# A change to a kernel

A Trainium2 kernel in raw Bass. Each change is traced through the code before it is run; then its result is given, and at the end why.

## The inputs

From the reference program:

~~~python
D_MODEL = 1024
BATCH = 1
SEQ = 256
DEPTH = 2
CHUNK = 64
Q_BLOCK = 128
CONV_DIM = D_MODEL // 2
CONV_WIDTH = 3
HG_HEADS = 4
HG_DK = 128
HG_DV = (D_MODEL // 2) // HG_HEADS
HG_FDIM = HG_HEADS * HG_DK
HG_WIDTH = HG_HEADS * HG_DV
SB_HEADS = 16
SB_HEAD_DIM = D_MODEL // SB_HEADS
SB_WIDTH = SB_HEADS * SB_HEAD_DIM
D_FF = 4 * D_MODEL
N_EVEN = (DEPTH + 1) // 2
N_ODD = DEPTH // 2
AB_IN = 3 * CONV_DIM + 2 * HG_FDIM + 2 * HG_WIDTH
AB_MIX = CONV_DIM + HG_WIDTH
AB_SPLITS = [CONV_DIM, 2 * CONV_DIM, 3 * CONV_DIM,
             3 * CONV_DIM + HG_FDIM, 3 * CONV_DIM + 2 * HG_FDIM,
             3 * CONV_DIM + 2 * HG_FDIM + HG_WIDTH]
EPS = 1e-6
SSM_GROUP = 16
N_GROUPS = D_MODEL // SSM_GROUP
SSM_STATE = 64
N_HEADS = 16
HEAD_DIM = D_MODEL // N_HEADS
ATTN_DIM = N_HEADS * HEAD_DIM
D_FF_2 = 4 * D_MODEL
N_A_LAYERS = DEPTH // 2
N_B_LAYERS = DEPTH - N_A_LAYERS
RMS_EPS = 1e-6
DT_MIN = 1e-3
DT_MAX = 1e-1
_drawn_inputs = setup_inputs
def setup_inputs(seed=0):
    out = dict(first_inputs(seed))
    for name, value in second_inputs(seed + 1).items():
        if name != "x":
            out[name + "_2"] = value
    return out
def setup_inputs(seed=0):
    import zlib
    import numpy as np
    out = dict(_drawn_inputs(seed))
    spreads = {}
    factors = {'norm_mix': 4.422,
     'norm_mlp': 20.273,
     'hg_norm': 64.0,
     'lb_logits': 6.332,
     'q_norm': 200.0,
     'k_norm': 200.0,
     'mix_norm_2': 60.011,
     'ssm_log_dt_2': 27.096,
     'ssm_a_re_2': 64.0,
     'ssm_a_im_2': 24.896,
     'ssm_b_re_2': 36.504,
     'ssm_b_im_2': 34.632,
     'ssm_c_re_2': 35.336,
     'ssm_c_im_2': 35.848,
     'kv_norm_2': 57.532,
     'mlp_norm_2': 31.239,
     'w_qkv': 5.119,
     'w_out_c': 5.06,
     'b_f_2': 7.678}
    for name, (base, spread) in spreads.items():
        noise = np.random.default_rng([zlib.crc32(name.encode()), seed]).standard_normal(out[name].shape)
        drawn = base * np.exp(spread * noise) if base else spread * noise
        out[name] = __import__('jax').numpy.asarray(drawn.astype(out[name].dtype))
    for name, factor in factors.items():
        out[name] = (out[name] * factor).astype(out[name].dtype)
    return out
~~~

## The kernel

This version passes the check below. Parts that the changes do not touch are left out, as marked.

~~~python
from contextlib import ExitStack
import numpy as np
import concourse.bass as bass
from concourse import mybir
F32 = mybir.dt.float32
F32R = mybir.dt.float32r
I32 = mybir.dt.int32
ALU = mybir.AluOpType
ACT = mybir.ActivationFunctionType
AX = mybir.AxisListType
P = 128
D = 1024
S = 256
KT = D // P
FF = 4 * D
CW = 2 * P
NB = S // P
EPS = 1e-6
UNITS = 6 * D // P
START_GROUPS = 4
ADA_COLS = 7 * 512 + P
MLP_CHUNKS = FF // CW
HG_HEADS = 4
HEADS = 16
HD = D // HEADS
ARENA = 24576
# ... lines 27 to 37 left out
PARAM_COLS = [("c", KT), ("ada_b", 2 * UNITS), ("norm_mix", 2 * KT), ("norm_mlp", 2 * KT), ("lb", 12),
              ("hg_norm", 4), ("conv_w", 12), ("q_norm", 1), ("k_norm", 1), ("mix_norm_2", 2 * KT),
              ("mlp_norm_2", 2 * KT), ("kv_norm_2", KT), ("final_norm_2", KT), ("ssm_d", KT), ("b_f", 1)]
Q_IN, Q_V0, Q_OUT0, Q_MLP0 = 0, 12, 14, 18
Q_QK, Q_V1, Q_OUT1, Q_MLP1 = 50, 58, 62, 66
# ... lines 43 to 48 stand in the diff
        self.sem = ctx.enter_context(nc.semaphore(name))
        self.name, self.table, self.n = name, table, 0
    def mark(self, *key):
        self.n += 1
        self.table[(self.name,) + key] = self.n
        return self.sem, 1
    def at(self, *key):
        return self.sem, self.table.get((self.name,) + key, 1)
    def last(self):
        return self.sem, self.n
# ... lines 59 to 64 left out
def write(nc, p, out, table):
    ctx = ExitStack()
    with ctx:
        pe, vec, act, pool, sp = nc.tensor, nc.vector, nc.scalar, nc.gpsimd, nc.sync
        def sb(name, shape, dt=F32):
            return ctx.enter_context(nc.sbuf_tensor(name, shape, dt))
# ... lines 71 to 79 left out
        stage = [sb(f"w_stage{s}", [P, 2048]) for s in range(2)]
        whi = [sb(f"w_hi{s}", [P, 2048], F32R) for s in range(2)]
        wlo = [sb(f"w_lo{s}", [P, 2048], F32R) for s in range(2)]
        ada = sb("ada_stage", [P, 4, KT * P])
        ada_rows = sb("ada_rows", [P, 4, P])
        cpad = sb("c_padded", [P, KT, 32])
        mod = sb("mod", [P, 2 * UNITS])
        ident = sb("ident", [P, P])
# ... lines 88 to 93 stand in the diff
        jt = sb("rotate", [P, P])
        rstd = sb("rstd", [P, S])
        gain = sb("gain", [P, KT])
        small = sb("small", [P, 64])
        arena = sb("arena", [P, ARENA])
# ... lines 99 to 104 left out
        PS = ctx.enter_context(nc.psum_tensor("PS", [P, 4096], F32))
        act_y = act_a
        par = {}
# ... lines 108 to 111 left out
        def bank(b, n=512):
            return PS[:, b * 512:b * 512 + n]
# ... lines 114 to 122 left out
        par_here, par2_here, x_here = sem("params_here"), sem("params2_here"), sem("x_here")
# ... lines 124 to 126 left out
        pool_step = signal("gpsimd_step")
        w_lo = signal("w_lo_ready")
        vec_mod = signal("modulation_ready")
        vec_norm = signal("vector_norm_step")
        vec_out = signal("vector_evacuated")
        vec_mlp = signal("vector_mlp_step")
        vec_mix = signal("vector_mixer_step")
# ... lines 134 to 136 left out
        act_out = signal("scalar_evacuated")
        act_mlp = signal("scalar_mlp_step")
        act_mix = signal("scalar_mixer_step")
        w_used = signal("w_used")
        ada_read = signal("ada_stage_read")
# ... lines 142 to 144 left out
        pe_mix = signal("tensor_mixer_step")
        sgn, nsgn = small[:, 40:41], small[:, 41:42]
        u0, vt0 = carve(24 * S, NB * 512)
        u0 = u0.rearrange("p (m t) -> p m t", m=24)
        vt0 = vt0.rearrange("p (b n) -> p b n", b=NB)
# ... lines 150 to 155 left out
        vt2 = vt2.rearrange("p (b n) -> p b n", b=NB)
        squares0 = arena[:, 0:KT * S].rearrange("p (k t) -> p k t", k=KT)
        masks = [arena[:, ARENA - 1024 + n * P:ARENA - 1024 + (n + 1) * P] for n in range(8)]
        adaf = ada[:].rearrange("p s n -> p (s n)")
        squares_ssm = adaf[:, 2048:4096].rearrange("p (k t) -> p k t", k=KT)
# ... lines 161 to 166 stand in the diff
            pool.memset(eps[:], EPS)
            pool.memset(one[:], 1.0)
            pool.memset(halfpi[:], float(np.pi / 2)).then_inc(*pool_step.mark())
            pool.wait_ge(*pool_step.last())
            pool.affine_select(out=ident[:], in_=ident[:], compare_op=ALU.not_equal, fill=1.0, base=0,
# ... lines 172 to 174 left out
            pool.wait_ge(*pool_step.last())
            pool.affine_select(out=jt[:], in_=jt[:], compare_op=ALU.not_equal, fill=1.0, base=64,
                               pattern=[[-1, P]], channel_multiplier=1).then_inc(*pool_step.mark())
            pool.wait_ge(*pool_step.last())
            pool.memset(blk[0:64, 0:64], 1.0 / HD).then_inc(*pool_step.mark())
            pool.wait_ge(*pool_step.last())
            pool.memset(blk[64:128, 64:128], 1.0 / HD).then_inc(*consts.mark())
            pool.wait_ge(*consts.last())
# ... lines 183 to 202 left out
            pool.tensor_copy(masks[7], ident[:]).then_inc(*pool_step.mark("masks"))
# ... lines 204 to 211 left out
        def sync_group(g):
            for kh in range(2):
# ... lines 214 to 221 left out
                sp.dma_start(t.rearrange("p (a n) -> p a n", a=4), src).then_inc(here, 16)
        def pe_group(g, row_bank=7):
            if g >= START_GROUPS + 1:
                pe.wait_ge(*ada_row.at(g - 1))
            for kh in range(2):
                t, here, n = ada_slot(g, kh)
                t = t.rearrange("p (a k n) -> p a k n", a=4, k=4)
                pe.wait_ge(here, 16 * n)
                for k in range(4):
                    for a in range(4):
                        m = pe.matmul(PS[32 * a:32 * a + 32, row_bank * 512:row_bank * 512 + P],
                                      cpad[:, 4 * kh + k, :], t[:, a, k, :], start=kh == 0 and k == 0,
                                      stop=kh == 1 and k == 3, skip_group_check=True, tile_position=(0, 32 * a))
                m.then_inc(*ada_read.mark(2 * (g - START_GROUPS) + kh))
        def act_rows(g, row_bank=7):
            act.wait_ge(*ada_read.at(2 * (g - START_GROUPS) + 1))
# ... lines 238 to 250 stand in the diff
            vec.scalar_tensor_tensor(gain[:], scale_cols, 1.0, g, ALU.add, ALU.mult).then_inc(
                *vec_norm.mark(j, "gain"))
            vec.wait_ge(*vec_norm.last())
        def act_prep(q):
            s = q % 2
            act.wait_ge(w_here[s], 16 * (q // 2 + 1))
            if q >= 2:
                act.wait_ge(*w_used.at(q - 2))
            for h in range(2):
                c = slice(h * 1024, (h + 1) * 1024)
                act.activation(whi[s][:, c], stage[s][:, c], ACT.Copy).then_inc(*w_hi.mark(q, h))
        def vec_prep(q):
            s = q % 2
            for h in range(2):
                c = slice(h * 1024, (h + 1) * 1024)
                vec.wait_ge(*w_hi.at(q, h))
                vec.tensor_tensor(wlo[s][:, c], stage[s][:, c], whi[s][:, c].bitcast(F32),
                                  ALU.subtract).then_inc(*w_lo.mark(q, h))
        def pe_up(q, o_of, token_major=False, wide=False, lo_of=None, norm=None, free=False):
            s = q % 2
            wh = whi[s][:].rearrange("p (k n) -> p k n", k=KT)
            wl = wlo[s][:].rearrange("p (k n) -> p k n", k=KT)
            h_hi, h_lo = (hh_wide, hl_wide) if wide else (hh, hl)
            pe.wait_ge(*w_lo.at(q, 0))
            for t in range(2):
                o, c = o_of(t), slice(t * P, (t + 1) * P)
                for k in range(KT):
                    if t == 0 and k == KT // 2:
                        pe.wait_ge(*w_lo.at(q, 1))
                    if t == 0 and lo_of is not None:
                        pe.wait_ge(*lo_of(k))
                    for n, (w, a) in enumerate(((wh, h_hi), (wh, h_lo), (wl, h_hi))):
                        first, last = k == 0 and n == 0, k == KT - 1 and n == 2
                        if token_major:
                            m = pe.matmul(o, a[:, k, c], w[:, k, :], start=first, stop=last)
                        else:
                            m = pe.matmul(o, w[:, k, c], a[:, k, :], start=first, stop=last)
                    if t == 1 and free and k < KT - 1:
                        m.then_inc(*h_free.mark(q, k))
                if t == 1:
                    m.then_inc(*w_used.mark(q))
                if norm is not None:
                    (pe_strips, pe_sum)[t](norm)
        def half_bank(q):
            return lambda t: PS[:, q % 2 * 512 + t * S:q % 2 * 512 + (t + 1) * S]
        def pe_gemm(q0, n, evacuated, token_major=False, lo_of=None, norm=None, after=None, free=False):
            for i in range(n):
                q = q0 + i
                if i >= 2:
                    pe.wait_ge(*evacuated(q - 2))
                pe_up(q, half_bank(q), token_major, lo_of=lo_of if i == 0 else None,
                      norm=norm if i == 0 else None, free=free and i == n - 1)
                if after is not None and i in after:
                    after[i]()
        def act_copies(q0, n, dst, token_major=False, scale=None, before_last=None):
            for i in range(n):
                q = q0 + i
                act_prep(q + 1)
                if i == n - 1 and before_last is not None:
                    before_last()
                act.wait_ge(*w_used.at(q))
                if scale is not None:
                    for b in range(NB):
                        m = act.activation(dst[:, b, i * CW:(i + 1) * CW], bank(q % 2)[:, b * S:(b + 1) * S],
                                           ACT.Copy, scale=scale[:, b:b + 1])
                else:
                    o = dst[:, :, i * CW:(i + 1) * CW] if token_major else dst[:, 2 * i:2 * i + 2, :]
                    m = act.activation(o, bank(q % 2).rearrange("p (a t) -> p a t", a=2), ACT.Copy)
                m.then_inc(*act_out.mark(q))
        def vec_scaled(q0, n, dst, scale=None, before=None, after=None):
# ... lines 321 to 360 left out
        def added(j, q0):
            return lambda q: vec_norm.at(j, "x", 2 * (q - q0) + 1)
        def preps(prep, q0, n):
            for q in range(q0, q0 + n):
                prep(q + 1)
# ... lines 366 to 448 left out
        def pe_mlp(l, j, groups=None, between=None):
# ... lines 450 to 461 left out
            def down(q, c):
# ... lines 463 to 465 left out
                pe.wait_ge(*vec_mlp.at(l, c, "lo"))
                for kk in range(2):
                    pe.wait_ge(*w_lo.at(q, kk))
                    a_h, a_l = ah[:, kk * S:(kk + 1) * S], al[:, kk * S:(kk + 1) * S]
                    for n in range(KT):
                        cc = slice(n * P, (n + 1) * P)
                        for i, (w, a) in enumerate(((wh, a_h), (wh, a_l), (wl, a_h))):
                            m = pe.matmul(PS[:, n * S:(n + 1) * S], w[:, kk, cc], a,
                                          start=c == 0 and kk == 0 and n % 2 == 0 and i == 0, stop=False,
                                          skip_group_check=True)
                m.then_inc(*w_used.mark(q))
            if l < 2:
                pe.wait_ge(*vec_norm.at(j, "shift lo"))
            up(q0, 0)
            for c in range(MLP_CHUNKS):
# ... lines 481 to 491 stand in the diff
            q0 = MLP_AT[l]
            def square(c):
                act.wait_ge(*vec_mlp.at(l, c, "evacuated"))
                if l < 2:
# ... lines 496 to 499 left out
                    act.wait_ge(*act_mlp.last())
                act.activation(act_a[:], act_a[:], ACT.Square).then_inc(*act_mlp.mark(l, c, "squared"))
            def split(c, q_before):
                act.wait_ge(*w_used.at(q_before))
                act.wait_ge(*act_mlp.at(l, c, "squared"))
                act.activation(ah[:], act_a[:], ACT.Copy).then_inc(*act_mlp.mark(l, c, "hi"))
# ... lines 506 to 509 left out
            for c in range(MLP_CHUNKS - 1):
                q = q0 + 2 * c + 1
                split(c, q - 1)
# ... lines 513 to 526 stand in the diff
            def evacuate(q, c):
                vec.wait_ge(*w_used.at(q))
                if c:
                    vec.wait_ge(*vec_mlp.at(l, c - 1, "lo"))
# ... lines 531 to 537 left out
            def split(c):
                vec.wait_ge(*act_mlp.at(l, c, "hi"))
                vec.tensor_tensor(al[:], act_a[:], ah[:].bitcast(F32), ALU.subtract).then_inc(
# ... lines 541 to 556 left out
        def vec_mlp_end(l, j, gate, g=None):
            vec.wait_ge(*w_used.at(MLP_AT[l] + 2 * MLP_CHUNKS - 1))
            for n in range(KT + 2):
                if n < KT:
                    vec.scalar_tensor_tensor(x[:, n, :], PS[:, n * S:(n + 1) * S],
                                             gate[:, n:n + 1] if gate is not None else one[:],
                                             x[:, n, :], ALU.mult, ALU.add).then_inc(*vec_norm.mark(j, "x", n))
                if n >= 2 and g is not None:
                    vec_tile_lo(j, n - 2, g)
        def act_mlp_end(j, g):
            for k in range(KT):
# ... lines 568 to 575 stand in the diff
        sc0h = sc0.rearrange("p (h t) -> p h t", h=HG_HEADS)
        sc1h = sc1[:, 0:512].rearrange("p (h t) -> p h t", h=HG_HEADS)
        hqf = u0[:, 12:16, :].rearrange("p h t -> p (h t)")
        hg_ex = small[:, 28:40]
# ... lines 580 to 651 stand in the diff
            lb, oml, tmp, ex = small[:, 16:20], small[:, 20:24], small[:, 24:28], hg_ex
            vec.tensor_tensor(tmp, lg[:, 0:4], lg[:, 4:8], ALU.max).then_inc(*vec_mix.mark())
# ... lines 654 to 661 stand in the diff
            settle()
            vec.tensor_tensor(tmp, tmp, ex[:, 8:12], ALU.add).then_inc(*vec_mix.mark())
            settle()
            vec.reciprocal(tmp, tmp).then_inc(*vec_mix.mark())
# ... lines 666 to 679 stand in the diff
                for b, dst in ((0, sc0h[:, :, 0:P]), (1, sc1h)):
# ... lines 681 to 688 stand in the diff
                def seg(t):
                    return t.rearrange("p (n a c) -> p n a c", a=2, c=c)
                left_total = seg(pre)[:, :, 0, c - 1:c].to_broadcast([P, n, c])
                right_total = seg(pre)[:, :, 1, c - 1:c].to_broadcast([P, n, c])
                settle()
                if lev >= 2:
                    vec.wait_ge(*pe_mix.at("hgrn scores", lev - 2))
                vec.tensor_tensor(seg(q_)[:, :, 1, :], seg(hqf)[:, :, 1, :], seg(pre)[:, :, 1, :],
# ... lines 697 to 745 stand in the diff
                                  ALU.subtract).then_inc(*vec_mix.mark("hgrn lo", m))
        def qkv_bank(i, t):
# ... lines 748 to 754 stand in the diff
                if i >= 2:
                    pe.wait_ge(*act_out.at(q - 2))
                width = S + 2 if i < 8 else S
# ... lines 758 to 768 stand in the diff
                if i == 0:
                    act_part(2)
                    act_root(2)
                if i == 7:
                    for k in range(KT):
                        act.wait_ge(*vec_norm.at(2, "normed", k))
                        act_wait_free(q, k)
                        act.activation(hh[:, k, :], xn[:, k, :], ACT.Identity, bias=shift[:, k:k + 1]).then_inc(
                            *act_norm.mark(2, "hi in full", k))
                if i < 8:
                    act.wait_ge(*vec_out.at(q))
                    for t in range(2):
                        o = qk1[:, 2 * i + t, :]
                        m = act.activation(o, o, ACT.Identity, bias=shift_out(i)[:, t:t + 1])
                else:
# ... lines 784 to 791 stand in the diff
                vec_prep(q + 1)
                if i == 0:
                    vec_rstd(2)
                if i == 7:
                    for k in range(KT):
                        vec.wait_ge(*act_norm.at(2, "hi in full", k))
                        vec.scalar_tensor_tensor(hl[:, k, :], xn[:, k, :], shift[:, k:k + 1],
                                                 hh[:, k, :].bitcast(F32), ALU.add, ALU.subtract).then_inc(
                            *vec_norm.mark(2, "lo in full", k))
                if i < 8:
                    vec.wait_ge(*w_used.at(q))
# ... lines 803 to 810 left out
        def pe_attend_out(name, h, w_s0, w_s1, vt):
# ... lines 812 to 814 left out
            pe.matmul(o[:, P:S], vt[:, 1, h * HD:(h + 1) * HD], w_s1, start=False, stop=True,
                      skip_group_check=True).then_inc(*pe_mix.mark(name, "out", h))
# ... lines 817 to 844 left out
        def pe_stick(side):
# ... lines 846 to 1265 left out
            def settle():
                vec.wait_ge(*vec_mix.last())
# ... lines 1268 to 1391 left out
            def settle():
                vec.wait_ge(*vec_mix.last())
# ... lines 1394 to 1519 left out
        def act_first_modulated():
            act.wait_ge(*vec_norm.at(0, "gain"))
            for t in range(KT):
                act.activation(hh[:, t, :], xa[:, t, :], ACT.Identity, bias=mod[:, t:t + 1],
                               scale=gain[:, t:t + 1]).then_inc(*act_norm.mark(0, "hi", t))
# ... lines 1525 to 1535 left out
        def vec_first_modulated():
            for t in range(KT):
                vec.tensor_scalar(squares0[:, t, :], xa[:, t, :], gain[:, t:t + 1], mod[:, t:t + 1],
                                  ALU.mult, ALU.add).then_inc(*vec_norm.mark(0, "modulated", t))
            for t in range(KT):
                vec.wait_ge(*vec_norm.at(0, "modulated", t))
                vec.wait_ge(*act_norm.at(0, "hi", t))
                vec.tensor_tensor(hl[:, t, :], squares0[:, t, :], hh[:, t, :].bitcast(F32),
                                  ALU.subtract).then_inc(*vec_norm.mark(0, "lo", t // 2 * 2))
        gate1, gate2 = mod[:, 16:24], mod[:, 40:48]
        gate1b, gate2b = mod[:, UNITS + 16:UNITS + 24], mod[:, UNITS + 40:UNITS + 48]
        SHIFTS = {1: mod[:, 24:32], 2: mod[:, UNITS:UNITS + 8], 3: mod[:, UNITS + 24:UNITS + 32]}
        NORMS = {1: gain, 2: gain, 3: gain,
                 4: par["mix_norm_2"][:, 0:KT], 5: par["mlp_norm_2"][:, 0:KT],
                 6: par["kv_norm_2"], 7: par["mlp_norm_2"][:, KT:2 * KT],
                 8: par["final_norm_2"], 9: par["mix_norm_2"][:, KT:2 * KT]}
# ... lines 1552 to 1564 stand in the diff
                    sync_weights(g // 2)
            for q in range(2, TOTAL):
                sync_weights(q)
                for g in groups.get(q, ()):
# ... lines 1569 to 1574 stand in the diff
            pool_states_to_outputs()
            pool_ssm_toeplitz()
            pool_gates()
            pool_fox()
        def scalar_program():
            act.dma_start(ptile[:, KT:], p["params"][:, KT:]).then_inc(par2_here, 16)
            act.dma_start(x[:], p["x"]).then_inc(x_here, 16)
            act.wait_ge(par_here, 16)
            act.activation(small[:, 8:16], par["c"], ACT.Sigmoid).then_inc(*act_mix.mark("c"))
            act.wait_ge(par2_here, 16)
# ... lines 1585 to 1607 stand in the diff
            act_mlp_program(1, 3, between=act_ssm_taps)
            act.wait_ge(*pool_step.at("toeplitz"))
# ... lines 1610 to 1633 left out
        def vector_program():
# ... lines 1635 to 1637 left out
            vec.wait_ge(par_here, 16)
            vec.wait_ge(*act_mix.at("c"))
            vec.wait_ge(*vec_mod.last())
# ... lines 1641 to 1665 stand in the diff
            vec_mlp_program(1, 3, between=vec_ssm_taps)
            vec.wait_ge(*pool_step.at("toeplitz"))
            vec_mlp_end(1, 4, gate2b)
# ... lines 1669 to 1684 left out
        def tensor_program():
            pe.wait_ge(*consts.at())
            pe_first_norm()
            pe.wait_ge(*vec_mod.at("c"))
            for g in range(START_GROUPS):
                pe_group(g, 2 + g)
# ... lines 1691 to 1703 stand in the diff
            pe_ssm()
            pe_gemm(Q_GLU, 8, vec_out.at, free=True)
            pe_mlp(2, 5)
            pe_gemm(Q_K2, 4, vec_out.at, lo_of=lo_of(6), norm=6, after={1: pe_gates})
# ... lines 1708 to 1727 left out
def cols(v):
    v = np.asarray(v)
    return v.reshape(-1, P).T
def layout(i):
# ... lines 1732 to 1749 left out
    both = lambda v: np.tile(v, 2)[:, None]
    pv = {"c": cols(g["c"]), "ada_b": cols(g["ada_b"]), "norm_mix": cols(g["norm_mix"]),
# ... lines 1752 to 1755 left out
          "ssm_d": cols(g["ssm_d_2"]), "b_f": np.tile(g["b_f_2"], P // HEADS)[:, None]}
# ... lines 1757 to 1778 left out
~~~

## The check

Each version is built for the chip and then run in the instruction-level simulator with its race detector on. The run must end, and the outputs must be finite and agree with the reference within bounds. A version can fail by a data race, a semaphore race, a deadlock, NaN or inf, wrong values, a read of memory that it has not written, or a refusal by the build. The simulator fills memory that was never written with NaN and refuses most reads of bytes that still belong to an earlier tile.

## Change 1, to the kernel above

~~~diff
--- before.py
+++ after.py
@@ -43,6 +43,7 @@
 Q_GLU, Q_MLP2 = 98, 106
 Q_K2, Q_V2, Q_Q2, Q_OUT2, Q_MLP3 = 138, 142, 146, 150, 154
 TOTAL = 186
+FIRST = (8, 9, 6, 7, 12, 13, 2, 3, 4, 5, 0, 1, 10, 11)
 MLP_AT = (Q_MLP0, Q_MLP1, Q_MLP2, Q_MLP3)
 class Signal:
     def __init__(self, nc, ctx, table, name):
@@ -88,6 +89,7 @@
         ones = sb("ones", [P, P])
         ones_h = sb("ones_h", [P, P])
         blk = sb("ones_blk", [P, P])
+        eps16 = sb("eps_16th", [P, 1])
         eps = sb("eps", [P, 1])
         one = sb("one", [P, 1])
         halfpi = sb("halfpi", [P, 1])
@@ -161,6 +163,7 @@
         def pool_constants():
             pool.memset(ident[:], 0.0)
             pool.memset(blk[:], 0.0)
+            pool.memset(eps16[:], EPS / 16)
             pool.memset(jt[:], 0.0)
             pool.memset(ones[:], 1.0 / D)
             pool.memset(ones_h[:], 1.0 / P)
@@ -238,13 +241,13 @@
             if g >= 4:
                 act.wait_ge(*ada_col.at(g - 4))
             act.activation(ada_rows[:, g % 4, :], bank(row_bank, P), ACT.Copy).then_inc(*ada_row.mark(g))
-        def pe_columns(g):
+        def pe_columns(g, at=ADA_COLS):
             pe.wait_ge(*ada_row.at(g))
-            pe.matmul(PS[:, ADA_COLS + 4 * g:ADA_COLS + 4 * g + 4], ada_rows[:, g % 4, :], ident[:, 0:97:32],
+            pe.matmul(PS[:, at + 4 * g:at + 4 * g + 4], ada_rows[:, g % 4, :], ident[:, 0:97:32],
                       start=True, stop=True, skip_group_check=True).then_inc(*ada_col.mark(g))
-        def vec_mod_add(a0, a1):
+        def vec_mod_add(a0, a1, at=ADA_COLS):
             vec.wait_ge(*ada_col.at(a1 // 4 - 1))
-            vec.tensor_tensor(mod[:, a0:a1], PS[:, ADA_COLS + a0:ADA_COLS + a1], par["ada_b"][:, a0:a1],
+            vec.tensor_tensor(mod[:, a0:a1], PS[:, at + a0:at + a1], par["ada_b"][:, a0:a1],
                               ALU.add).then_inc(*vec_mod.mark(a1))
             vec.wait_ge(*vec_mod.last())
         def vec_gain(j, g, scale_cols):
@@ -481,11 +484,13 @@
                 if c + 1 < MLP_CHUNKS:
                     up(q0 + 2 * c + 1, c + 1)
                 down(q0 + 2 * c + 2 if c + 1 < MLP_CHUNKS else q0 + 2 * c + 1, c)
-                if groups is not None and 1 <= c <= 12:
+                if groups is not None and c:
                     if c % 2:
-                        pe_group(groups + (c - 1) // 2)
-                    else:
-                        pe_columns(groups + (c - 1) // 2)
+                        pe_group(groups + c // 2)
+                    if c % 2 == 0:
+                        pe_columns(groups + c // 2 - 1)
+                    if c == MLP_CHUNKS - 1:
+                        pe_columns(groups + c // 2)
                 if between is not None and c == 7:
                     between()
         def act_mlp_program(l, j, groups=None, between=None):
@@ -513,14 +518,16 @@
                 act_prep(q + 1)
                 square(c + 1)
                 act_prep(q + 2)
-                if groups is not None and c % 2 and c <= 11:
-                    act_rows(groups + (c - 1) // 2)
+                if groups is not None and c % 2:
+                    act_rows(groups + c // 2)
                 if between is not None and c == 7:
                     between()
             q = q0 + 2 * MLP_CHUNKS - 1
             split(MLP_CHUNKS - 1, q - 1)
             if q + 1 < TOTAL:
                 act_prep(q + 1)
+            if groups is not None:
+                act_rows(groups + MLP_CHUNKS // 2 - 1)
         def vec_mlp_program(l, j, between=None):
             q0 = MLP_AT[l]
             a2 = act_a[:].rearrange("p (a t) -> p a t", a=2)
@@ -568,8 +575,8 @@
                 act_tile_hi(j, k, g)
                 act_tile_square(j, k)
         HG0 = 24 * S + NB * 512
-        pre, suf, ql, kl, kk_, sc0, sc1, y_, t1, ql2, kl2, p_, cv = [
-            arena[:, HG0 + n * 1024:HG0 + (n + 1) * 1024] for n in range(13)]
+        pre, suf, ql, kl, kk_, sc0, sc1, y_, t1, ql2, kl2, p_, cv, t0 = [
+            arena[:, HG0 + n * 1024:HG0 + (n + 1) * 1024] for n in range(14)]
         a_b, a_c, a_h, hq, hf, hg = (u0[:, 4 * n:4 * n + 4, :] for n in range(6))
         def heads(t):
             return t.rearrange("p (h t) -> p h t", h=HG_HEADS)
@@ -580,72 +587,112 @@
         hg_keys = [(ql, kl), (ql2, kl2)]
         def score_bank(lev):
             return 4 if lev < 0 else 2 + 2 * (lev % 2)
-        def pe_hgrn(groups):
-            def block_scores(lev, key, query):
-                for b in range(NB):
-                    for h in range(HG_HEADS):
-                        cols = slice(h * S + b * P, h * S + (b + 1) * P)
-                        o = (score_bank(lev) + b) * 512 + h * P
-                        m = pe.matmul(PS[:, o:o + P], key[:, cols], query[:, cols], start=True, stop=True)
-                m.then_inc(*pe_mix.mark("hgrn scores", lev))
-            pe.wait_ge(*vec_mix.at("hgrn keys"))
-            block_scores(-1, kk_, hqf)
-            for lev in range(7):
-                if lev:
-                    pe_columns(groups + lev - 1)
-                pe_group(groups + lev)
-                q_, k_ = hg_keys[lev % 2]
+        def pool_hgrn():
+            for h in range(2):
+                pool.wait_ge(*ada_read.at(h - 2))
+            for t in (ql, kl, ql2, kl2, sc0):
+                pool.memset(t, 0.0)
+            pool.memset(sc1[:, 0:512], 0.0)
+            pool.memset(suf, 1.0).then_inc(*pool_step.mark("hgrn cleared"))
+        def pe_hgrn_level(lev):
+            if lev < 0:
+                pe.wait_ge(*vec_mix.at("hgrn keys"))
+                pe.wait_ge(*act_out.at(3))
+                query, key = hqf, kk_
+            else:
+                query, key = hg_keys[lev % 2]
                 if lev >= 1:
                     pe.wait_ge(*vec_mix.at("hgrn kept", lev - 2))
                 pe.wait_ge(*vec_mix.at("hgrn scaled", lev))
-                block_scores(lev, k_, q_)
-            pe_columns(groups + 6)
-            pe_group(groups + 7)
-            pe_columns(groups + 7)
-            q_, k_ = hg_keys[1]
-            pe.wait_ge(*vec_mix.at("hgrn scaled", 7))
-            for h in range(HG_HEADS):
-                m = pe.matmul(PS[:, h * P:(h + 1) * P], k_[:, h * S:h * S + P], q_[:, h * S + P:(h + 1) * S],
-                              start=True, stop=True)
-            m.then_inc(*pe_mix.mark("hgrn far"))
+            if lev == 7:
+                for h in range(HG_HEADS):
+                    m = pe.matmul(PS[:, 3072 + h * P:3072 + (h + 1) * P], key[:, h * S:h * S + P],
+                                  query[:, h * S + P:(h + 1) * S], start=True, stop=True)
+                m.then_inc(*pe_mix.mark("hgrn far"))
+                return
+            for b in range(NB):
+                for h in range(HG_HEADS):
+                    cols = slice(h * S + b * P, h * S + (b + 1) * P)
+                    o = (score_bank(lev) + b) * 512 + h * P
+                    m = pe.matmul(PS[:, o:o + P], key[:, cols], query[:, cols], start=True, stop=True)
+            m.then_inc(*pe_mix.mark("hgrn scores", lev))
+        def first_dst(i):
+            n = FIRST[i]
+            if n < 12:
+                return u0[:, 2 * n:2 * n + 2, :]
+            return vt0[:, :, (n - 12) * CW:(n - 11) * CW]
+        MIX0_LEVELS = {4 + n: n - 1 for n in range(9)}
+        MIX0_GROUPS = {2: 4, 5: 5, 8: 6, 11: 7}
+        def pe_mixer0():
+            for i in range(14):
+                if i >= 2:
+                    pe.wait_ge(*act_out.at(i - 2))
+                pe_up(i, half_bank(i), FIRST[i] >= 12,
+                      lo_of=(lambda k: vec_norm.at(0, "lo", k // 2 * 2)) if i == 0 else None)
+                if i - 1 in MIX0_GROUPS:
+                    pe_columns(MIX0_GROUPS[i - 1])
+                if i in MIX0_LEVELS:
+                    pe_hgrn_level(MIX0_LEVELS[i])
+                if i in MIX0_GROUPS:
+                    pe_group(MIX0_GROUPS[i])
+            pe_group(8)
             pe.wait_ge(*vec_mix.at("hgrn scores"))
             for h in range(HG_HEADS):
                 o_h = PS[:, 2048 + h * S:2048 + (h + 1) * S]
                 pe.matmul(o_h, vt0[:, 0, h * P:(h + 1) * P], sc0h[:, h, :], start=True, stop=False,
                           skip_group_check=True)
-                m = pe.matmul(o_h[:, P:S], vt0[:, 1, h * P:(h + 1) * P], sc1h[:, h, :], start=False, stop=True,
-                              skip_group_check=True)
-            m.then_inc(*pe_mix.mark("hgrn out"))
-            pe.wait_ge(*act_mix.at("hgrn squares"))
-            for b in range(2):
-                m = pe.matmul(bank(2 + b), ones_h[:], ql[:, b * 512:(b + 1) * 512], start=True, stop=True)
+                pe.matmul(o_h[:, P:S], vt0[:, 1, h * P:(h + 1) * P], sc1h[:, h, :], start=False, stop=True,
+                          skip_group_check=True).then_inc(*pe_mix.mark("hgrn out", h))
+            pe_columns(8)
+            for h in range(HG_HEADS):
+                pe.wait_ge(*act_mix.at("hgrn squares", h))
+                m = pe.matmul(PS[32 * h:32 * h + 32, 1024:1024 + S], ones_h[:, 0:32], heads(ql)[:, h, :],
+                              start=True, stop=True, skip_group_check=True, tile_position=(0, 32 * h))
             m.then_inc(*pe_mix.mark("hgrn sums"))
-            pe.wait_ge(*vec_mix.at("hgrn lo", 7))
-        def act_hgrn(groups):
-            act.wait_ge(*act_out.last())
-            act.activation(hf, hf, ACT.Sigmoid).then_inc(*act_mix.mark("hgrn forget"))
-            act.activation(heads(y_), hg, ACT.Sigmoid).then_inc(*act_mix.mark("hgrn gate"))
-            act.wait_ge(*vec_mix.at("hgrn logits"))
-            act.activation(hg_ex, hg_ex, ACT.Exp).then_inc(*act_mix.mark("hgrn exp"))
-            for g in range(groups, groups + 8):
-                act_rows(g)
-            act.wait_ge(*pe_mix.at("hgrn out"))
-            act.activation(ql, PS[:, 2048:3072], ACT.Square).then_inc(*act_mix.mark("hgrn squares"))
-            act.wait_ge(*pe_mix.at("hgrn sums"))
-            act.activation(kl, PS[:, 1024:2048], ACT.Sqrt, bias=eps[:]).then_inc(*act_mix.mark("hgrn root"))
+            pe_group(9)
+            pe.wait_ge(*vec_mix.at("hgrn rstd"))
+            for h in range(HG_HEADS):
+                pe.matmul(hgrn_spread(h), ones_h[32 * h:32 * h + 32, :], kl[32 * h:32 * h + 32, 0:S], start=True,
+                          stop=True, tile_position=(32 * h, 0)).then_inc(
+                    *pe_mix.mark("hgrn spread", h))
+            pe_columns(9)
+        def hgrn_spread(h):
+            return bank((2, 3, 6, 4)[h], S)
+        def act_mixer0():
+            for i in range(14):
+                act_prep(i + 1)
+                act.wait_ge(*w_used.at(i))
+                z = bank(i % 2).rearrange("p (a t) -> p a t", a=2)
+                if i == 12 or i == 13:
+                    act.activation(heads(y_)[:, 2 * i - 24:2 * i - 22, :], z, ACT.Sigmoid).then_inc(
+                        *act_mix.mark("hgrn gate", i))
+                act.activation(first_dst(i), z, ACT.Sigmoid if i < 2 else ACT.Copy).then_inc(*act_out.mark(i))
+                if i in MIX0_GROUPS:
+                    act_rows(MIX0_GROUPS[i])
+                if i == 11:
+                    cw = par["conv_w"]
+                    act.wait_ge(*vec_mix.at("conv product"))
+                    for tap, d in ((2, cv), (1, t1), (0, t0)):
+                        for m in range(4):
+                            a = act.activation(heads(d)[:, m, :], heads(p_)[:, m, :], ACT.Copy,
+                                               scale=cw[:, 4 * tap + m:4 * tap + m + 1])
+                        a.then_inc(*act_mix.mark("conv tap", tap))
+            act_rows(8)
             act.wait_ge(*vec_mix.at("conv"))
             for m in range(4):
                 act.activation(hh[:, m, :], heads(cv)[:, m, :], ACT.Copy).then_inc(*act_mix.mark("hgrn hi", m))
-            act.wait_ge(*vec_mix.at("hgrn y"))
+            for h in range(HG_HEADS):
+                act.wait_ge(*pe_mix.at("hgrn out", h | 1))
+                act.activation(heads(ql)[:, h, :], PS[:, 2048 + h * S:2048 + (h + 1) * S], ACT.Square).then_inc(
+                    *act_mix.mark("hgrn squares", h))
+            act.wait_ge(*pe_mix.at("hgrn sums"))
+            act.activation(kl[:, 0:S], PS[:, 1024:1024 + S], ACT.Sqrt, bias=eps16[:], scale=1 / 16).then_inc(
+                *act_mix.mark("hgrn root"))
+            act_rows(9)
             for m in range(4, 8):
+                act.wait_ge(*vec_mix.at("hgrn y", m))
                 act.activation(hh[:, m, :], heads(y_)[:, m - 4, :], ACT.Copy).then_inc(*act_mix.mark("hgrn hi", m))
-        def vec_hgrn():
-            vec.wait_ge(*act_out.at(Q_OUT0 - 1))
-            vec.memset(suf, 1.0)
-            for t in (ql, kl, ql2, kl2):
-                vec.memset(t, 0.0)
-            vec.memset(sc0, 0.0)
-            vec.memset(sc1[:, 0:512], 0.0)
+        def vec_hgrn_bounds():
             def settle():
                 vec.wait_ge(*vec_mix.last())
             lg = par["lb"]
@@ -654,8 +701,8 @@
             settle()
             vec.tensor_tensor(tmp, tmp, lg[:, 8:12], ALU.max).then_inc(*vec_mix.mark())
             settle()
-            for r in range(3):
-                vec.tensor_tensor(ex[:, 4 * r:4 * r + 4], lg[:, 4 * r:4 * r + 4], tmp, ALU.subtract).then_inc(
+            for q in range(3):
+                vec.tensor_tensor(ex[:, 4 * q:4 * q + 4], lg[:, 4 * q:4 * q + 4], tmp, ALU.subtract).then_inc(
                     *vec_mix.mark("hgrn logits"))
             vec.wait_ge(*act_mix.at("hgrn exp"))
             vec.tensor_tensor(tmp, ex[:, 0:4], ex[:, 4:8], ALU.add).then_inc(*vec_mix.mark())
@@ -666,14 +713,19 @@
             settle()
             vec.tensor_tensor(lb, ex[:, 0:4], tmp, ALU.mult).then_inc(*vec_mix.mark())
             settle()
-            vec.tensor_scalar(oml, lb, -1.0, 1.0, ALU.mult, ALU.add).then_inc(*vec_mix.mark())
-            vec.wait_ge(*act_mix.at("hgrn forget"))
-            settle()
-            for h in range(HG_HEADS):
-                vec.tensor_scalar(heads(pre)[:, h, :], hf[:, h, :], oml[:, h:h + 1], lb[:, h:h + 1],
-                                  ALU.mult, ALU.add).then_inc(*vec_mix.mark())
-            settle()
-            vec.tensor_scalar(kk_, pre, -1.0, 1.0, ALU.mult, ALU.add).then_inc(*vec_mix.mark("hgrn keys"))
+            vec.tensor_scalar(oml, lb, -1.0, 1.0, ALU.mult, ALU.add).then_inc(*vec_mix.mark("hgrn bounds"))
+        def vec_mixer0():
+            lb, oml = small[:, 16:20], small[:, 20:24]
+            def settle():
+                vec.wait_ge(*vec_mix.last())
+            def forget():
+                vec.wait_ge(*act_out.at(1))
+                vec.wait_ge(*vec_mix.at("hgrn bounds"))
+                for h in range(HG_HEADS):
+                    vec.tensor_scalar(heads(pre)[:, h, :], hf[:, h, :], oml[:, h:h + 1], lb[:, h:h + 1],
+                                      ALU.mult, ALU.add).then_inc(*vec_mix.mark())
+                settle()
+                vec.tensor_scalar(kk_, pre, -1.0, 1.0, ALU.mult, ALU.add).then_inc(*vec_mix.mark("hgrn keys"))
             def keep_scores(lev):
                 vec.wait_ge(*pe_mix.at("hgrn scores", lev))
                 mask = masks[lev if lev >= 0 else 7]
@@ -681,8 +733,7 @@
                     vec.copy_predicated(dst, mask.bitcast(I32).unsqueeze(1).to_broadcast([P, HG_HEADS, P]),
                                         bank(score_bank(lev) + b).rearrange("p (h t) -> p h t", h=HG_HEADS)
                                         ).then_inc(*vec_mix.mark("hgrn kept", lev))
-            vec.wait_ge(*pool_step.at("masks"))
-            for lev in range(8):
+            def level(lev):
                 c = 2 ** lev
                 q_, k_ = hg_keys[lev % 2]
                 n = HG_HEADS * S // (2 * c)
@@ -697,49 +748,69 @@
                                   ALU.mult).then_inc(*vec_mix.mark())
                 vec.tensor_tensor(seg(k_)[:, :, 0, :], seg(kk_)[:, :, 0, :], seg(suf)[:, :, 0, :],
                                   ALU.mult).then_inc(*vec_mix.mark("hgrn scaled", lev))
-                settle()
                 if lev < 7:
+                    settle()
                     vec.tensor_tensor(seg(suf)[:, :, 0, :], seg(suf)[:, :, 0, :], right_total,
                                       ALU.mult).then_inc(*vec_mix.mark())
                     settle()
                     vec.tensor_tensor(seg(pre)[:, :, 1, :], seg(pre)[:, :, 1, :], left_total,
                                       ALU.mult).then_inc(*vec_mix.mark())
-                    keep_scores(lev - 1)
-                else:
+            def conv_product():
+                vec.wait_ge(*act_out.at(9))
+                vec.tensor_tensor(heads(p_), a_c, a_h, ALU.mult).then_inc(*vec_mix.mark("conv product"))
+            def conv_sum():
+                for sh, tap, d in ((1, 1, t1), (2, 0, t0)):
+                    vec.wait_ge(*act_mix.at("conv tap", tap))
+                    settle()
+                    vec.tensor_tensor(heads(cv)[:, :, sh:S], heads(cv)[:, :, sh:S], heads(d)[:, :, 0:S - sh],
+                                      ALU.add).then_inc(*vec_mix.mark())
+                settle()
+                vec.tensor_tensor(heads(cv), heads(cv), a_b, ALU.mult).then_inc(*vec_mix.mark("conv"))
+            def gated(i):
+                two = slice(2 * i - 24, 2 * i - 22)
+                vec.wait_ge(*act_out.at(i))
+                vec.tensor_tensor(heads(y_)[:, two, :], heads(y_)[:, two, :], hg[:, two, :], ALU.mult).then_inc(
+                    *vec_mix.mark("hgrn gated", i))
+            for i in range(14):
+                vec_prep(i + 1)
+                if i == 2:
+                    forget()
+                if i == 3:
+                    vec.wait_ge(*pool_step.at("masks"))
+                    vec.wait_ge(*pool_step.at("hgrn cleared"))
+                if i == 4:
+                    vec.wait_ge(*act_out.at(3))
+                if 4 <= i <= 11:
+                    level(i - 4)
+                    keep_scores(i - 5)
+                if i == 10:
+                    conv_product()
+                if i == 12:
+                    settle()
                     keep_scores(6)
+                    vec.wait_ge(*pe_mix.at("hgrn far"))
                     settle()
-                    vec.wait_ge(*pe_mix.at("hgrn far"))
-                    vec.tensor_copy(sc0h[:, :, P:S], bank(0).rearrange("p (h t) -> p h t", h=HG_HEADS)).then_inc(
+                    vec.tensor_copy(sc0h[:, :, P:S], bank(6).rearrange("p (h t) -> p h t", h=HG_HEADS)).then_inc(
                         *vec_mix.mark("hgrn scores"))
-            cw = par["conv_w"]
-            vec.tensor_tensor(heads(p_), a_c, a_h, ALU.mult).then_inc(*vec_mix.mark())
-            settle()
-            for m in range(4):
-                vec.tensor_scalar(heads(cv)[:, m, :], heads(p_)[:, m, :], cw[:, 8 + m:9 + m], None,
-                                  ALU.mult).then_inc(*vec_mix.mark())
-            for tap, sh in ((1, 1), (0, 2)):
-                settle()
-                for m in range(4):
-                    d = heads(cv)[:, m, sh:S]
-                    vec.scalar_tensor_tensor(d, heads(p_)[:, m, 0:S - sh], cw[:, 4 * tap + m:4 * tap + m + 1], d,
-                                             ALU.mult, ALU.add).then_inc(*vec_mix.mark())
-            settle()
-            vec.tensor_tensor(heads(cv), heads(cv), a_b, ALU.mult).then_inc(*vec_mix.mark("conv"))
-            vec.wait_ge(*act_mix.at("hgrn root"))
-            vec.reciprocal(kl, kl).then_inc(*vec_mix.mark())
+                    conv_sum()
+            gated(12)
+            gated(13)
             for m in range(4):
                 vec.wait_ge(*act_mix.at("hgrn hi", m))
                 vec.tensor_tensor(hl[:, m, :], heads(cv)[:, m, :], hh[:, m, :].bitcast(F32),
                                   ALU.subtract).then_inc(*vec_mix.mark("hgrn lo", m))
-            vec.wait_ge(*act_mix.at("hgrn gate"))
-            vec.tensor_tensor(heads(y_), heads(y_), hg, ALU.mult).then_inc(*vec_mix.mark())
-            settle()
+            vec.wait_ge(*vec_mix.at("hgrn gated", 13))
             for h in range(HG_HEADS):
-                vec.scalar_tensor_tensor(heads(t1)[:, h, :], PS[:, 2048 + h * S:2048 + (h + 1) * S],
-                                         par["hg_norm"][:, h:h + 1], heads(kl)[:, h, :],
-                                         ALU.mult, ALU.mult).then_inc(*vec_mix.mark())
-            settle()
-            vec.tensor_tensor(y_, y_, t1, ALU.mult).then_inc(*vec_mix.mark("hgrn y"))
+                vec.wait_ge(*act_mix.at("hgrn squares", h | 1))
+                vec.scalar_tensor_tensor(heads(y_)[:, h, :], PS[:, 2048 + h * S:2048 + (h + 1) * S],
+                                         par["hg_norm"][:, h:h + 1], heads(y_)[:, h, :],
+                                         ALU.mult, ALU.mult).then_inc(*vec_mix.mark("hgrn weighted", h))
+            vec.wait_ge(*act_mix.at("hgrn root"))
+            vec.reciprocal(kl[:, 0:S], kl[:, 0:S]).then_inc(*vec_mix.mark("hgrn rstd"))
+            for h in range(HG_HEADS):
+                vec.wait_ge(*pe_mix.at("hgrn spread", h))
+                vec.tensor_tensor(heads(y_)[:, h, :], heads(y_)[:, h, :], hgrn_spread(h), ALU.mult).then_inc(
+                    *vec_mix.mark("hgrn y", 4 + h))
             for m in range(4, 8):
                 vec.wait_ge(*act_mix.at("hgrn hi", m))
                 vec.tensor_tensor(hl[:, m, :], heads(y_)[:, m - 4, :], hh[:, m, :].bitcast(F32),
@@ -748,7 +819,7 @@
             return (2 * (i % 2) + t) * 512
         def qkv_view(i):
             return PS[:, i % 2 * 1024:(i % 2 + 1) * 1024].rearrange("p (a n) -> p a n", a=2)[:, :, 0:S]
-        def pe_qkv(groups):
+        def pe_qkv():
             pe.wait_ge(*vec_norm.at(2, "shift lo"))
             for i in range(12):
                 q = Q_QK + i
@@ -758,11 +829,7 @@
                 pe_up(q, lambda t: PS[:, qkv_bank(i, t):qkv_bank(i, t) + width], i >= 8, i < 8,
                       {0: lo_of(2), 8: lambda k: vec_norm.at(2, "lo in full", k)}.get(i), 2 if i == 0 else None,
                       i == 7)
-                if i % 2:
-                    pe_columns(groups + i // 2)
-                else:
-                    pe_group(groups + i // 2)
-        def act_qkv(groups, shift):
+        def act_qkv(shift):
             for i in range(12):
                 q = Q_QK + i
                 act_prep(q + 1)
@@ -784,8 +851,6 @@
                     act.wait_ge(*w_used.at(q))
                     m = act.activation(vt1[:, :, (i - 8) * CW:(i - 7) * CW], qkv_view(i), ACT.Copy)
                 m.then_inc(*act_out.mark(q))
-                if i % 2 == 0:
-                    act_rows(groups + i // 2)
         def vec_qkv(g, shift):
             for i in range(12):
                 q = Q_QK + i
@@ -1552,13 +1617,14 @@
         def sync_weights(q):
             if q >= 2:
                 sp.wait_ge(*w_lo.at(q - 2, 1))
-            sp.dma_start(stage[q % 2][:], p["w"][q:q + 1, :, :].rearrange("a p n -> (a p) n")).then_inc(
+            at = FIRST[q] if q < 14 else q
+            sp.dma_start(stage[q % 2][:], p["w"][at:at + 1, :, :].rearrange("a p n -> (a p) n")).then_inc(
                 w_here[q % 2], 16)
         def sync_program():
             sp.dma_start(par["c"], p["params"][:, 0:KT]).then_inc(par_here, 16)
-            groups = {Q_OUT0 + 1: list(range(4, 12))}
-            groups |= {Q_MLP0 + 3 + 4 * n: [12 + n] for n in range(6)}
-            groups |= {Q_QK + 2 * n: [18 + n] for n in range(6)}
+            groups = {2: [4], 4: [5], 7: [6], 10: [7], 13: [8], 14: [9]}
+            groups |= {Q_MLP0 + 2 + 4 * n: [10 + n] for n in range(8)}
+            groups |= {Q_OUT1: [18], Q_OUT1 + 1: list(range(19, 24))}
             for g in range(START_GROUPS):
                 sync_group(g)
                 if g % 2:
@@ -1569,6 +1635,7 @@
                     sync_group(g)
         def gpsimd_program():
             pool_constants()
+            pool_hgrn()
             pool_masks()
             pool_stick()
             pool_inputs_to_states()
@@ -1585,23 +1652,24 @@
             act.wait_ge(x_here, 16)
             act.wait_ge(*consts.at())
             act_first_norm()
+            act.wait_ge(*vec_mix.at("hgrn logits"))
+            act.activation(hg_ex, hg_ex, ACT.Exp).then_inc(*act_mix.mark("hgrn exp"))
             for g in range(START_GROUPS):
                 act_rows(g, 2 + g)
                 if g % 2 == 0 and g:
                     act_prep(0)
             act_first_modulated()
-            act_copies(Q_IN, 12, u0)
-            act_copies(Q_V0, 2, vt0, token_major=True)
-            act_hgrn(4)
+            act_mixer0()
             act.wait_ge(*vec_norm.at(1, "gain"))
             act_shift_hi(1, SHIFTS[1])
             act_residual(Q_OUT0, 1, NORMS[1])
-            act_mlp_program(0, 1, groups=12)
+            act_mlp_program(0, 1, groups=10)
             act.wait_ge(*vec_norm.at(2, "gain"))
             act_shift_hi(2, SHIFTS[2])
             act_mlp_end(2, NORMS[2])
-            act_qkv(18, SHIFTS[2])
-            act_stick({12: act_ssm_load, 13: act_ssm_steps, 17: act_ssm_rotations})
+            act_qkv(SHIFTS[2])
+            side = {2 * n: (lambda n=n: act_rows(18 + n, 4)) for n in range(6)}
+            act_stick(side | {12: act_ssm_load, 15: act_ssm_steps, 18: act_ssm_rotations})
             act.wait_ge(*vec_norm.at(3, "gain"))
             act_shift_hi(3, SHIFTS[3])
             act_residual(Q_OUT1, 3, NORMS[3])
@@ -1641,25 +1709,25 @@
             vec.tensor_tensor(cpad[:, :, 0], small[:, 8:16], par["c"], ALU.mult).then_inc(*vec_mod.mark("c"))
             vec.wait_ge(x_here, 16)
             vec_first_norm()
+            vec.wait_ge(par2_here, 16)
+            vec_hgrn_bounds()
             vec_prep(0)
-            vec.wait_ge(par2_here, 16)
             vec_mod_add(0, 16)
             vec_gain(0, par["norm_mix"][:, 0:KT], mod[:, 8:16])
             vec_first_modulated()
-            preps(vec_prep, Q_IN, 14)
-            vec_hgrn()
-            vec_mod_add(16, 48)
+            vec_mixer0()
+            vec_mod_add(16, 40)
             vec_gain(1, par["norm_mlp"][:, 0:KT], mod[:, 32:40])
             vec_shift_lo(1, SHIFTS[1])
             vec_residual(Q_OUT0, 1, gate1, NORMS[1])
             vec_mlp_program(0, 1)
-            vec_mod_add(48, 72)
+            vec_mod_add(40, 64)
             vec_gain(2, par["norm_mix"][:, KT:2 * KT], mod[:, UNITS + 8:UNITS + 16])
             vec_shift_lo(2, SHIFTS[2])
             vec_mlp_end(0, 2, gate2, NORMS[2])
             vec_qkv(NORMS[2], SHIFTS[2])
-            vec_mod_add(72, 96)
-            vec_stick({15: vec_ssm_angles})
+            vec_mod_add(64, 72)
+            vec_stick({11: lambda: vec_mod_add(72, 96, 5 * 512), 17: vec_ssm_angles})
             vec_gain(3, par["norm_mlp"][:, KT:2 * KT], mod[:, UNITS + 32:UNITS + 40])
             vec_shift_lo(3, SHIFTS[3])
             vec_residual(Q_OUT1, 3, gate1b, NORMS[3])
@@ -1691,13 +1759,12 @@
                 if g:
                     pe_columns(g - 1)
             pe_columns(START_GROUPS - 1)
-            pe_gemm(Q_IN, 12, act_out.at, lo_of=lambda k: vec_norm.at(0, "lo", k // 2 * 2))
-            pe_gemm(Q_V0, 2, act_out.at, token_major=True)
-            pe_hgrn(4)
-            pe_gemm(Q_OUT0, 4, added(1, Q_OUT0), free=True)
-            pe_mlp(0, 1, groups=12)
-            pe_qkv(18)
-            pe_stick({})
+            pe_mixer0()
+            pe_gemm(Q_OUT0, 4, added(1, Q_OUT0), lo_of=lambda k: vec_mix.at("hgrn lo", k), free=True)
+            pe_mlp(0, 1, groups=10)
+            pe_qkv()
+            pe_stick({2 * n + t: (lambda n=n, t=t: pe_columns(18 + n, 5 * 512) if t else pe_group(18 + n, 4))
+                      for n in range(6) for t in range(2)})
             pe_gemm(Q_OUT1, 4, added(3, Q_OUT1), free=True)
             pe_mlp(1, 3, between=pe_ssm_taps)
             pe_full(4)
~~~

### Trace

1. Hunks in order.
- `FIRST` permutes the first 14 weight blocks; `eps16` is a new [P,1] constant.
- `pe_columns` and `vec_mod_add` gain a base `at`.
- `pe_mlp` and `act_mlp_program` now run eight ada groups in 16 chunks, through bank 7.
- The arena gains `t0`. `pool_hgrn` takes over the clears. The HGRN levels, convolution and gate are interleaved with the 14 input blocks, using banks 2 to 6.
- `pe_qkv` and `act_qkv` lose their groups.
- The DMA group schedule, the `vec_mod_add` ranges and the stick side tables change. Groups 18 to 23 use bank 4 for rows and bank 5 for columns.

2. Do the permuted blocks land where their readers look? Trips 0,1 are blocks 8,9, giving `u0[16:20]`, which is `hf`. Trips 2,3 give `hq`, trips 4,5 `vt0`, trips 6..9 `a_c` and `a_h`, trips 10,11 `a_b`, and trips 12,13 `hg`. `forget` waits `act_out.at(1)`, level 0 waits `act_out.at(3)` and `conv_product` waits `act_out.at(9)`. `a_b` is covered by the wait on `"conv tap"`, since Act issues the taps after copy 11. `sync_weights` applies the same `FIRST`. The indices agree.

3. Arena: HG0 = 6144+1024 = 7168, and fourteen 1024-column pieces end at 21504, below the masks at 23552. The clears wait for `ada_read` keys -2 and -1. These are group 3's two halves, because 2*(3-4)+kh gives -2 and -1. Vec waits `"hgrn cleared"` at trip 3, before level 0 reads `suf`. The placement of `xa` and of the early ada slots is in left-out lines, so nothing is concluded about them.

4. Score banks. Level -1 uses banks 4,5, level 0 uses 2,3 and level 1 uses 4,5 after `"hgrn kept", -1`. Level 6 uses 2,3 after kept 4. Level 7 writes bank 6 at column 3072, and Vec reads `bank(6)`. Key buffers: before `level(lev)` writes, Vec waits for scores `lev-2`, so PE has finished with that pair.
At trip 11 `keep_scores(6)` runs, and trip 12 repeats it. Banks 2,3 still hold level 6, the mask is the same, and a `settle()` separates the two writes. The repetition changes no value.

5. Could trips block each other? PE level n-1 runs at trip 4+n. Level 6 at PE trip 11 needs `"hgrn scaled", 6` from Vec trip 10. Vec trip 10 needs scores 5 from PE trip 10, and `pe_up(11)` needs `w_lo(11)` from the start of Vec trip 10. Act trip 11 needs `"conv product"`, the end of Vec trip 10. Its `act_rows(7)` needs PE `pe_group(7)`, which follows level 6. The chain only goes backward in trips. On the DMA queue, group 5 follows weight 4 and needs group 4's read at PE trip 2. Group 8 follows weight 13 and needs group 7's read at trip 11. Weight 14 precedes group 9. No cycle appears.

6. The new norm. Sums give the mean in 32 rows per head. Act computes sqrt(mean/16 + EPS/16), a quarter of the root, so its reciprocal is four times rstd. The spread contracts 32 rows of 1/128: 32/128*4 = 1. Row positions 32h match the operand partitions. The spreads go to banks 2, 3, 6 and 4, so different row tiles do not share a bank. Bank 4's last Vec read precedes `"hgrn rstd"`, and bank 2's Sqrt precedes it too. Squares and weighted reads wait on `h | 1`, both halves of a bank. These hold.

7. Writes to `hh` start after `w_used.at(13)`, waited at the last trip. `hl` follows each `"hgrn hi"`. `y_` goes from sigmoid to gated to weighted to spread product, each with a wait: `act_out.at(i)`, `"hgrn gated", 13`, `"hgrn spread", h`. The output GEMM waits `"hgrn lo", k`. The convolution taps 2, 1, 0 take shifts 0, 1, 2 as before. The early Exp has `"hgrn logits"` before it and `"hgrn exp"` after it; Vec reaches both without needing a later Act step.

8. Bank 7 in the first MLP. PE: c=1 `pe_group(10)`, c=2 `pe_columns(10)`, ..., c=13 `pe_group(16)`, c=14 `pe_columns(16)`, c=15 `pe_group(17)` then `pe_columns(17)`. Act: rows 10..16 at c=1..13, then row 17 after the loop. DMA group 17 at weight 48 needs group 16's read at c=13, whose weights end at 46, so there is no stall.
After `vec_mlp_program(0, 1)` Vec runs `vec_mod_add(40, 64)`. Its wait is `ada_col.at(a1 // 4 - 1)` = key 15. It then reads `PS[:, ADA_COLS + 40:ADA_COLS + 64]`, in bank 7, all partitions.

9. What orders that read against the later writers of bank 7? PE enters `down(49, 15)` after `vec_mlp.at(0, 15, "lo")`, which Vec marks before the mod read. `pe_group(17)` then waits `ada_row.at(16)` and the DMA, neither coming from the mod read. `pe_columns(17)` waits `ada_row.at(17)`, and Act's row copy waits only PE. So `pe_group(17)`, `act_rows(17)` and `pe_columns(17)` are unordered with Vec's read. The bytes are disjoint: 3584..3711 and columns 68..71 of the tail, against 40..63. The bank and quadrants are the same, and the Trainium skill's PSUM page says guarding must be by bank and quadrant, whichever bytes are touched. Before the change, `vec_mod_add(48, 72)` waited key 17, the last group of that MLP, so it met no later writer there.

10. Does likely timing separate them? After `"lo"` PE has 48 matmuls in `down(15)` before group 17, while Vec has little printed work. A detector that only sees overlap in time could miss it; one that asks for an ordering chain cannot find one in the printed lines.

11. Elsewhere: `vec_mod_add(16, 40)` waits key 9, and group 10 comes only after the norm that Vec makes later, so it is ordered. `vec_mod_add(64, 72)` waits key 17, the last bank 7 group. Groups 18 to 23 in banks 4 and 5 depend on `pe_stick` lines left out.

12. Weighing: the mixer rewrite closes on values, waits and banks. The place that stays open is bank 7 between Vec's read of columns 40..63 and PE and Act handling group 17, with no semaphore between them. The forecast is a data race of the PSUM bank kind. A pass remains quite possible if only actual overlap or shared bytes count, because the read probably falls during `down(15)`.

Verdict before the run: it fails with a data race (chance of passing: 48 in 100).

### Result

The version failed with a data race.

~~~text
PsumBankConflict: PSUM bank conflict (core 0): DVE READ(PS) and the earlier PE WRITE(PS) both use PSUM bank 7, partitions 0-31, and nothing orders them: the earlier instruction is PE instruction #3014 and engine DVE is only synchronized with PE instructions through #3013.
Prior Instruction I-8400 :  PE Matmult wait:S[ada_rows_copied]>=17 out=[dt.float32@PS_set+3776:[[4096, 128], [1, 4]]] in=[dt.float32@ident_set:[[128, 128], [32, 4]], dt.float32@ada_rows_set:[[512, 128], [1, 128]]] start_tensor_calc=True stop_tensor_calc=True tile_size=(128, 128) tile_position=(0, 0)  update:S[ada_columns]++1
Current Instruction I-3463 : DVE TensorTensor wait:S[ada_columns]>=16 out=[dt.float32@mod_set+40:[[96, 128], [1, 24]]] in=[dt.float32@PS_set+3752:[[4096, 128], [1, 24]], dt.float32@params_set+48:[[223, 128], [1, 24]]] op=AluOpType.add  update:S[modulation_ready]++1
~~~

## Trying a fix

DVE reads PS+3752 under ada_columns>=16, and PE #3014, beyond the synchronized #3013, is `pe_columns(16)` at 3776. The read can wait for group 17, bank 7's last user; taking columns 40 to 72 there supplies key 17 and drops the later separate read.

~~~diff
--- before.py
+++ after.py
@@ -1722,10 +1722,9 @@
             vec_residual(Q_OUT0, 1, gate1, NORMS[1])
             vec_mlp_program(0, 1)
-            vec_mod_add(40, 64)
+            vec_mod_add(40, 72)
             vec_gain(2, par["norm_mix"][:, KT:2 * KT], mod[:, UNITS + 8:UNITS + 16])
             vec_shift_lo(2, SHIFTS[2])
             vec_mlp_end(0, 2, gate2, NORMS[2])
             vec_qkv(NORMS[2], SHIFTS[2])
-            vec_mod_add(64, 72)
             vec_stick({11: lambda: vec_mod_add(72, 96, 5 * 512), 17: vec_ssm_angles})
             vec_gain(3, par["norm_mlp"][:, KT:2 * KT], mod[:, UNITS + 32:UNITS + 40])
~~~

Key 17 is marked by `pe_columns(17)`, after every row and column write of groups 16 and 17 and after Act's row copy, so the bank 7 read follows them all. PE and Act reach group 17 without waiting for this read, so no cycle is seen. A left-out reader of key 64 is unlikely. The main risk is a second fault in the stick section, where banks 4 and 5 carry groups 18 to 23 among left-out lines. A pass is more likely than not. Chance of passing: 80 in 100.

The patched version passed the check.

The pass confirms that waiting for key 17 orders the bank 7 read. The patch cures the fault and gives up the overlap of Vec's read and following norm work with `pe_columns(16)` and group 17. "bank 7's last user" holds only for the ada groups; later use rests on left-out lines, as does the forecast's guess about key 64. The pass does not show chip behaviour, since the patched version was not run on a chip.

## Why change 1 failed

The message and the Trainium skill's PSUM page count bank and quadrant, so disjoint columns protect nothing. Before the change, the modulation read waited for the last group of that MLP.

By that page, a TensorE write and a VectorE read that overlap there raise an error and mostly spoil the read, so on a chip such an overlap would end the run with that error. This was not run on a chip.

The trace in hindsight. The forecast was right. Step 9 decided it: key 15 waited, later groups still in bank 7, guarding by bank and quadrant. The reported pair was missed, however. Step 9 lists only `pe_group(17)`, `act_rows(17)` and `pe_columns(17)`, and step 12 rests on "PE and Act handling group 17". The message names group 16's columns, which step 8 had placed at c=14 without testing them against the read. Group 17 was unordered by the same printed chain, though no run reports it; the patched version makes the read wait for it. The result settles step 10's doubt: the checker wants an ordering chain. Steps 3 and 11 left `xa`, the early ada slots and `pe_stick` to left-out lines; the patched version passed with those parts unchanged.

To carry over. When more work is fitted into a phase that shares a PSUM bank with a later read by another engine, check that every access of that phase by the other engines to that bank and quadrant, read or write, is ordered either before the read or after it. A wait for the last write to the columns it reads does not order the later writes to other columns.
